# A change to a kernel

A Trainium2 kernel in raw Bass. Each change is traced through the code before it is run; then its result is given, and at the end why.

## The inputs

From the reference program:

~~~python
D_MODEL = 1024
BATCH = 1
SEQ = 256
DEPTH = 2
N_META = 16
GRID_W = 64
BLOCK = 128
FRONT_PAD = BLOCK - N_META
EPS = 1e-6
D_FF = 4 * D_MODEL
A_HEADS = 4
A_DK = 128
A_DV = 128
A_CHUNK = 64
A_CONV = 5
A_QKW = A_HEADS * A_DK
A_VW = A_HEADS * A_DV
B_HEADS = 8
B_KV = 2
B_HD = 64
B_WIN = 128
B_QW = B_HEADS * B_HD
B_KVW = B_KV * B_HD
C_HEADS = 8
C_KV = 2
C_HD = 128
C_QW = C_HEADS * C_HD
C_KVW = C_KV * C_HD
ROPE_THETA = 10000.0
MIX_AB = A_VW + B_QW
AB_SIZES = (A_QKW, A_QKW, A_VW, A_VW, 2 * A_HEADS, 2 * A_HEADS, B_QW, B_KVW, B_KVW)
IN_AB = sum(AB_SIZES)
IN_C = C_QW + 2 * C_KVW
N_MEM = 256
NEG_INF = -1e30
HEAD_DIM = 64
ROPE_DIM = HEAD_DIM // 4
ROPE_THETA_2 = 500000.0
A_HEADS_2 = 8
A_WIDTH = A_HEADS_2 * HEAD_DIM
MOBA_BLOCK = 256
MOBA_TOPK = 3
MOBA_QCHUNK = 32
B_GROUPS = 8
B_WIDTH = B_GROUPS * HEAD_DIM
GMLP_CHUNK = 128
GLA_HEADS = 4
GLA_DK = (D_MODEL // 2) // GLA_HEADS
GLA_DV = D_MODEL // GLA_HEADS
GLA_LOWRANK = 16
GLA_TAU = 16.0
GLA_CHUNK = 64
def setup_inputs(seed=0):
    out = dict(first_inputs(seed))
    for name, value in second_inputs(seed + 1).items():
        if name != "x":
            out[name + "_2"] = value
    return out
def setup_inputs(seed=0):
    import zlib
    import numpy as np
    out = dict(_drawn_inputs(seed))
    spreads = {}
    factors = {'attn_norm_g': 3.498,
     'a_out_norm_g': 5.881,
     'b_q_norm_g': 8.0,
     'b_k_norm_g': 8.0,
     'b_sink': 8.0,
     'c_q_norm_g': 8.0,
     'c_k_norm_g': 8.0,
     'norm_mix_2': 3.08,
     'norm_mem_q_2': 8.0,
     'norm_mem_kv_2': 8.0,
     'norm_ffn_2': 3.991,
     'ev_q_gain_2': 8.0,
     'ev_k_gain_2': 8.0,
     'ev_b_s_2': 8.0,
     'ev_ln_g_2': 8.0,
     'ev_ln_b_2': 8.0,
     'od_b_g_2': 8.0,
     'od_o_gain_2': 7.978,
     'xa_q_gain_2': 8.0,
     'xa_k_gain_2': 8.0}
    for name, (base, spread) in spreads.items():
        noise = np.random.default_rng([zlib.crc32(name.encode()), seed]).standard_normal(out[name].shape)
        drawn = base * np.exp(spread * noise) if base else spread * noise
        out[name] = jnp.asarray(drawn.astype(out[name].dtype))
    for name, factor in factors.items():
        out[name] = (out[name] * factor).astype(out[name].dtype)
    return out
~~~

## The kernel

This version passes the check below. Parts that the changes do not touch are left out, as marked.

~~~python
from contextlib import ExitStack
import numpy as np
import concourse.bass as bass
from concourse import mybir
F32, F32R, I32 = mybir.dt.float32, mybir.dt.float32r, mybir.dt.int32
ALU, ACT, AX = mybir.AluOpType, mybir.ActivationFunctionType, mybir.AxisListType
P = 128
D = 1024
KD = D // P
NMETA, SEQ, GRID_W = 16, 256, 64
T = NMETA + SEQ
REAL = slice(NMETA, T)
# ... lines 13 to 25 left out
TILE = 64
# ... lines 27 to 30 left out
def shape_constants():
# ... lines 32 to 57 left out
    col = np.concatenate([meta, np.tile(np.arange(GRID_W), SEQ // GRID_W)]).astype(np.float32)
# ... lines 59 to 69 left out
    for level in range(LEVELS):
        b = 1 << level
        row, col = i[:, None] % TILE, np.arange(TILE)[None, :]
# ... lines 73 to 151 left out
def program(nc, w, out):
# ... lines 153 to 155 left out
    with ExitStack() as ctx:
# ... lines 157 to 176 left out
        work = sb("work", [P, 2656])
        att = sb("att", [P, 2128])
        mx = sb("mx", [P, 14304])
# ... lines 180 to 184 left out
        def area(tensor, at, *shape):
            n = int(np.prod(shape))
            ap = tensor[:, at:at + n]
            if len(shape) == 2:
                ap = ap.rearrange("p (a b) -> p a b", a=shape[0])
            if len(shape) == 3:
                ap = ap.rearrange("p (a b c) -> p a b c", a=shape[0], b=shape[1])
            return ap
# ... lines 193 to 203 left out
        def col(name, k=0):
            c = LATE_ROWS[name] + k
            return late[:, c:c + 1]
        ff_z, ff_s, ff_a = area(work, 0, 2, T), area(work, 544, 2, T), area(work, 1088, 2, T)
        hn_sq, hn_r, hn_n, hn_t = area(work, 0, 2, 512), area(work, 1024, 2, T), area(work, 1568, 2, T), area(work, 2112, 2, T)
# ... lines 209 to 214 left out
        x_rows, meta_rows = area(mx, 0, 2, D), area(mx, 2 * D, D)
        gain_rows, late_rows = area(mx, 3 * D, P), area(mx, 3 * D + P, P)
        mem_rows = area(mx, 8192, 2, D)
        PAD = T + 4
        xa = area(mx, 0, 12, PAD)
        v_tok, k_tok = area(mx, 0, 3, 4, P), area(mx, 1536, 3, 4, P)
        za = area(mx, 3312, 4, T)
        qb, kb, kdup, vb = area(mx, 4400, 4, T), area(mx, 5488, T), area(mx, 5760, 2, T), area(mx, 6304, 3, P)
        qkv = area(mx, 6688, 12, T)
        o_delta = qkv[:, 8:12]
        inner = area(mx, 9952, 2176 + 2176)
        qe_f, qe_b = area(mx, 5488, 1152), area(att, 0, 1152)
        state = area(mx, 4400, 2, 4, P)
# ... lines 228 to 230 left out
        dm = {chain: area(work, BLOCK * r, BLOCK) for r, chain in enumerate(CHAINS)}
# ... lines 232 to 241 left out
        kdec = {(0, 0): area(a_lo_f32, 0, BLOCK), (2, 1): area(a_lo_f32, BLOCK, BLOCK),
                (1, 0): area(work, 4 * BLOCK, BLOCK), (1, 1): area(squares[:].rearrange("p a t -> p (a t)"), 0, BLOCK)}
# ... lines 244 to 248 left out
        head_sq, head_cos, head_sin = area(att, 0, 2, SEQ), area(mx, 3584, 2, SEQ), area(mx, 4096, 2, SEQ)
        turn_cos, turn_sin = area(mx, 0, 2, SEQ), area(mx, 512, 2, SEQ)
        pair_p, pair_pt = area(att, 0, 4, SEQ), area(att, 1024, 8, P)
        pair_m, pair_nm, pair_den, pair_inv = (area(small, 720 + 4 * i, 2, 2) for i in range(4))
        pair_sq = area(work, 1568, 2, 2 * SEQ)
# ... lines 254 to 261 left out
        qc, kc, vc = area(mx, 0, 8, SEQ), area(mx, 2048, 2, T), area(mx, 2592, 3, SEQ)
        xk, xv, xq = area(mx, 0, 8, SEQ), area(mx, 2048, 2, D), area(mx, 4096, 8, SEQ)
        mq, mk, mv = area(mx, 4096, 4, SEQ), area(mx, 5120, 4, SEQ), area(mx, 6144, 2, BLOCK)
        gu, gv, gt = area(mx, 7168, 4, SEQ), area(mx, 8192, 2, BLOCK), area(mx, 9216, 2, BLOCK)
        ws_rows, ws_t = gt, area(mx, 10240, 8, P)
        ln_g, ln_b, b_s = area(mx, 11264, BLOCK), area(mx, 11776, BLOCK), area(mx, 12288, 4, P)
        cos_m, sin_m = area(mx, 12800, SEQ), area(mx, 13056, SEQ)
        angle = area(att, 0, 4, SEQ)
        pos_i = area(mx, 13312, SEQ)
        lq, lk, lv, lr = area(mx, 4096, 4, SEQ), area(mx, 5120, 4, SEQ), area(mx, 6144, 2, D), area(mx, 8192, 8, SEQ)
        la, lo_t = area(mx, 10240, 4, SEQ), area(mx, 11264, 8, SEQ)
        wg1, wg2 = area(small, 300, KD, 16), area(mx, 13312, BLOCK)
        scan_keep = area(mx, 13824, SEQ)
# ... lines 275 to 277 left out
        q_ext, l_tmp, ks_t = area(work, 0, 4, 5 * 64), area(work, 1536, 4, SEQ), lo_t[:, 0:4]
        g_mu, g_var, l_dec = area(small, 16, 16), area(small, 32, 16), area(small, 48, 4, 4)
        out_rows = area(mx, 0, 2, D)
# ... lines 281 to 296 left out
        at_turned, at_copied, at_summed = sem("at_turned"), sem("at_copied"), sem("at_summed")
        query_squared, query_summed, query_scaled = sem("query_squared"), sem("query_summed"), sem("query_scaled")
        pair_scored, pair_max, pair_exp, pair_prob = sem("pair_scored"), sem("pair_max"), sem("pair_exp"), sem("pair_prob")
        pair_turned, pair_copied, pair_summed = sem("pair_turned"), sem("pair_copied"), sem("pair_summed")
# ... lines 301 to 307 stand in the diff
            "l_q l_qc l_qx l_off l_offc l_low l_lowc l_w_high l_w_low l_o l_oc l_qk l_scan rope_angle rope_sin silu_done silu_r ws_read "
            "ws_turned ").split()}
        landed_at, tile_at, wide, quarter_done, so_far = [], [0], [], [], [0, 0]
        for ph in phases.values():
# ... lines 312 to 321 left out
        def raw_quarter(b, q):
            slot = raw[:, b % 2]
            if wide[b]:
                slot = slot.rearrange("p (k two) n -> p k (two n)", two=2)
            n = (2 if wide[b] else 1) * P
            return slot[:, :, q * n:(q + 1) * n]
# ... lines 328 to 344 left out
        WINDOW_PAIRS, GATE_TILE = 8, 12
        WINDOW_UNITS = WINDOW_PAIRS + 1
# ... lines 347 to 358 left out
        conv_part, conv_pair, conv_four = area(mx, 9952, 2, T), area(mx, 9952 + 2 * T, 2, T), area(mx, 9952 + 4 * T, 2, 4, T)
        def delta_sums(h):
            return tile_bank[h][:, 0:T] if h < 3 else b5[:, 0:T]
# ... lines 362 to 372 stand in the diff
        EARLY_PARTS = 4
        def part_bank(t):
            return b6 if t < EARLY_PARTS else tile_bank[t % 4]
# ... lines 376 to 434 left out
        def delta_turns():
            for source in (8, 4):
                for m in range(3):
                    yield m, source
# ... lines 439 to 444 left out
        def _(sp):
# ... lines 446 to 448 left out
            def rows(target, at, n, source):
                sp.dma_start(target[at:at + n], source).then_inc(rows_in, 16)
            def late_parameters():
                R = LATE_ROWS
                rows(late_rows, R["conv"], 60, w["conv_w_a"].rearrange("o j (t p) -> (o j t) p", p=P))
# ... lines 454 to 462 left out
            def load(b, loads, g=None):
                if b >= 2:
                    sp.wait_ge(low_split, looped(4 * (b - 1), 4 * LOOP_BLOCKS, g))
                for into, width, source in loads:
                    chunks = source.shape[1]
                    slot = raw[:, b % 2]
                    if wide[b]:
                        target = slot.rearrange("p (k two) n -> p k (two n)", two=2)[:, 0:chunks]
                    else:
                        target = slot[:, 0:chunks, into:into + width]
                    sp.dma_start(target, source).then_inc(raw_in[b % 2], 16)
# ... lines 474 to 490 left out
        def _(pe):
# ... lines 492 to 739 left out
            def delta_keys(chain):
# ... lines 741 to 743 left out
                mm.then_inc(M["d_gk"], 1)
            def delta_queries(chain):
                s, e, n = tokens_of(chain)
                pe.wait_ge(M["d_diff"], prepared(chain))
                pe.wait_ge(M["d_egr"], prepared(chain))
# ... lines 749 to 861 left out
            def state_update(chain):
                n = tokens_of(chain)[2]
                pe.wait_ge(M["d_kdec"], KEY_DECAYS.index(chain) + 1)
# ... lines 865 to 894 left out
            def gated_delta():
                pe.wait_ge(M["d_copied"], 6)
# ... lines 897 to 1039 left out
            def turn_rows(banks, jobs):
# ... lines 1041 to 1043 left out
                for lo, rows, source in jobs:
                    mm = pe.transpose(banks[n % len(banks)][:, lo:lo + rows], source, ident[0:rows, 0:rows])
# ... lines 1046 to 1050 left out
            for k in range(KD):
# ... lines 1052 to 1054 left out
                for lo, rows, source in ((0, NMETA, meta_rows[0:NMETA, ks]), (NMETA, P, x_rows[:, 0, ks]), (NMETA + P, P, x_rows[:, 1, ks])):
                    mm = pe.transpose(chunk_bank(k)[:, lo:lo + rows], source, ident[0:rows, 0:rows])
# ... lines 1057 to 1089 left out
            mm.then_inc(M["ab_turned"], 1)
# ... lines 1091 to 1093 left out
            def window_scores(k):
                if k >= 1:
                    pe.wait_ge(at_biased, k)
                if k < WINDOW_PAIRS:
                    m, j = pair_of(k)
                    for i in range(2):
                        mm = pe.matmul((b4, b5)[i][:, 0:T], qb[pair_heads(i), j, slice(*TILES[m])], kdup[pair_heads(i), j // 2],
                                       start=True, stop=True)
                else:
                    pe.wait_ge(M["q_meta"], 1)
                    for g in range(2):
                        mm = pe.matmul(b4[pair_heads(g), 0:T], q_meta[64:128, 4 * g:4 * g + 4], kdup[64:128, g],
                                       start=True, stop=True)
                mm.then_inc(at_scored, 1)
# ... lines 1108 to 1138 left out
                mm.then_inc(at_summed, 1)
            def delta_sum(which):
                if which == KEYS:
                    pe.wait_ge(tile_read, tile_at[first_of("ab_out")])
# ... lines 1143 to 1149 stand in the diff
            turn_list = list(delta_turns())
            def delta_turn(i, m, source):
                s, e = TILES[m]
                if source == 4:
# ... lines 1154 to 1159 stand in the diff
                    mm = pe.transpose(tile_bank[i % 4][0:e - s, h * P:(h + 1) * P], qkv[:, source + h, s:e], ident)
                mm.then_inc(M["d_turned"], 1)
            def delta_decays():
                pe.wait_ge(M["d_gates"], 1)
                for c, (s, e) in enumerate(TILES):
                    n = e - s
                    for d in range(2):
                        mm = pe.matmul(tile_bank[3][0:n, 8 * c + 4 * d:8 * c + 4 * d + 4], table(("tri_f", "tri_b")[d])[0:n, 0:n],
# ... lines 1168 to 1184 stand in the diff
                    qkvz_tile(2 * k + 3)
                if k == 1:
                    pe.wait_ge(M["d_cum_read"], 1)
# ... lines 1188 to 1195 stand in the diff
                delta_turn(i, m, source)
            op[0] += WINDOW_UNITS
            window_ready = op[0]
            gated_delta()
# ... lines 1200 to 1428 left out
        def _(act):
            op, fin, step = [0], [0], [0]
            normed, product = (u_hi, u_lo), (a_hi, a_lo)
            def link(ins):
                step[0] += 1
                ins.then_inc(act_step, 1)
                act.wait_ge(act_step, step[0])
            def split_high(b, q, g=None):
# ... lines 1437 to 1442 left out
                act.activation(quarter(w_hi, b, q), raw_quarter(b, q), ACT.Copy).then_inc(high_split, 1)
# ... lines 1444 to 1451 left out
            def finish_chunk(k, norm, ready, ts, source=None):
# ... lines 1453 to 1456 left out
                act.activation(normed[0][:, k, ts], x, ACT.Copy, scale=gain(norm, k)).then_inc(operand_high, 1)
# ... lines 1458 to 1460 left out
                act.activation(squares[:, f % 2, ts], x, ACT.Square).then_inc(squared, 1)
# ... lines 1462 to 1469 left out
            def norm_steps(units, used=lambda v, i: (hn_scaled, v - 1), banks=(b4, b5)):
                base = hn[0]
                def square(i):
                    source, columns, _, tokens, wait = units[i]
# ... lines 1474 to 1477 left out
                    act.activation(hn_sq[:, v % 2, 0:columns], source, ACT.Square).then_inc(hn_squared, 1)
# ... lines 1479 to 1507 left out
            def query_square(target, source, wait):
# ... lines 1509 to 1512 left out
                act.activation(target, source, ACT.Square).then_inc(query_squared, 1)
# ... lines 1514 to 1517 left out
            def attention(units, between=None):
# ... lines 1519 to 1547 left out
                def result(i):
                    x, v = units[i], base + i
                    act.wait_ge(at_summed, v + 1)
                    act.activation(attention_out(product[0], x), attention_bank(x, v), ACT.Copy).then_inc(operand_high, 1)
# ... lines 1552 to 1579 left out
            def pair_result(v):
                m, j = EV_PAIRS[v]
                act.wait_ge(pair_summed, v + 1)
                act.activation(product[0][:, j, 16 + m * P:16 + (m + 1) * P], b7[:, 0:P], ACT.Copy).then_inc(operand_high, 1)
# ... lines 1584 to 1589 left out
            def mlp_relu(name, norm, ts):
                first, base, f0 = phases[name].first, op[0], ff[0]
                def up(b, unit, g=None):
                    for t in range(4):
                        act.wait_ge(ff_ready, looped(f0 + 4 * unit + t + 1, 4 * LOOP_UNITS, g))
                        act.activation(product[0][:, 4 * (unit % 2) + t, ts], ff_a[:, t % 2, ts], ACT.Copy).then_inc(operand_high, 1)
# ... lines 1596 to 1617 left out
            def mlp_swiglu(name, norm, ts):
                b, n = phases[name].first, ts.stop - ts.start
                for i in range(D_FF2 // HALF):
                    for t in range(4):
                        if t < 2:
                            act.wait_ge(tile_read, tile_at[b] + t + 1)
                            act.activation(ff_s[:, t, 0:n], ff_z[:, t, 0:n], ACT.Silu).then_inc(silu_ready, 1)
                        else:
                            ff[0] += 1
                            act.wait_ge(ff_ready, ff[0])
                            act.activation(product[0][:, 2 * (i % 4) + t - 2, ts], ff_a[:, t - 2, 0:n], ACT.Copy)\
# ... lines 1629 to 1638 left out
            def log_and_exp():
                nc.scalar.preload_act_table_set("natural_log_exp_and_others")
# ... lines 1641 to 1643 left out
            def first_high(k):
                act.wait_ge(turned, k + 2)
                act.activation(u_hi[:, k], chunk_bank(k)[:, 0:T], ACT.Copy, scale=gain("attn0", k)).then_inc(operand_high, 1)
                op[0] += 1
            def first_square(k):
# ... lines 1649 to 1653 left out
                act.activation(squares[:, f % 2], hidden[:, k], ACT.Square).then_inc(squared, 1)
# ... lines 1655 to 1673 left out
            for g in range(2):
                act.activation(kdup[0:64, g, 0:SEQ], kb[64 * g:64 * g + 64, REAL], ACT.Copy)
                act.activation(kdup[0:64, g, SEQ:T], kb[64 * g:64 * g + 64, 0:NMETA], ACT.Copy)
                ins = act.activation(kdup[64:128, g], kb[64 * g:64 * g + 64], ACT.Copy)
            ins.then_inc(M["kv_dup"], 1)
            for odd in range(2):
                ins = act.activation(q_meta[64:128, odd:8:2], qb[64 * odd:64 * odd + 64, :, 0:NMETA], ACT.Copy)
# ... lines 1681 to 1683 left out
            act.wait_ge(M["d_first"], 1)
# ... lines 1685 to 1687 left out
            act.activation(d_tmp2, d_tmp2, ACT.Ln, bias=ones[:, 0:1]).then_inc(M["d_gate_exp"], 1)
            def window_exponents(k):
                act.wait_ge(at_max, k + 1)
                if k >= 2:
                    act.wait_ge(at_prob, k - 1)
                for i in range(2 if k < WINDOW_PAIRS else 1):
                    logits = win_s[:, k % 2, SINK_KEYS * i:SINK_KEYS * i + SINK_KEYS]
                    ins = act.activation(logits, logits, ACT.Exp, bias=win_nm[:, k % 2, i:i + 1],
                                         accum_out=win_den[:, k % 2, i:i + 1])
                ins.then_inc(at_exp, 1)
            def window_copies(k):
# ... lines 1699 to 1701 left out
                if k < WINDOW_PAIRS:
                    act.activation(win_pt[:, 0:4], b6[:].rearrange("p (c q) -> p c q", q=P), ACT.Copy)
                    ins = act.activation(win_pt[0:2 * NMETA, 4], tile_bank[3][0:2 * NMETA, 0:P], ACT.Copy)
                else:
                    act.activation(win_pt[0:NMETA, 0], b6[0:NMETA, 0:P], ACT.Copy)
                    ins = act.activation(win_pt[:, 1:3], b6[:, P:3 * P].rearrange("p (c q) -> p c q", q=P), ACT.Copy)
                ins.then_inc(at_copied, 1)
            def window_result(k):
                act.wait_ge(at_summed, k + 1)
                if k < WINDOW_PAIRS:
                    m, j = pair_of(k)
                    ins = act.activation(product[0][:, 4 + j, slice(*TILES[m])], b7[:, 0:P], ACT.Copy)
                else:
                    ins = act.activation(product[0][:, 4:8, 0:NMETA], b7[:, 0:4 * NMETA].rearrange("p (c q) -> p c q", q=NMETA),
                                         ACT.Copy)
                ins.then_inc(operand_high, 1)
                op[0] += 1
            def delta_logs(which):
                act.wait_ge(M["d_qsum"], which + 1)
                for h in range(A_HEADS):
                    ins = act.activation(delta_r[which][:, h], delta_sums(h), ACT.Ln, bias=eps)
                ins.then_inc(M["d_ln"], 1)
                act.wait_ge(M["d_ln"], which + 1)
                act.activation(delta_r[which], delta_r[which], ACT.Exp, scale=-0.5).then_inc(M["d_rs"], 1)
            def next_split(c):
                split_high(ab + 1 + c // 4, c % 4)
# ... lines 1728 to 1745 stand in the diff
                    act.wait_ge(M["d_cum_read"], 1)
                    act.activation(necc[0:NMETA, 0], gcc[0:NMETA, 0], ACT.Exp)
                    act.activation(necc[:, 1:3], gcc[:, 1:3], ACT.Exp).then_inc(M["d_gate_exp"], 1)
                if k == 8:
                    delta_logs(KEYS)
                if k >= 1:
                    window_result(k - 1)
                if k < 6:
# ... lines 1754 to 1769 stand in the diff
            for i, (m, source) in enumerate(delta_turns()):
# ... lines 1771 to 1777 stand in the diff
                act.wait_ge(M["d_diff"], prepared(chain))
                act.activation(dm[chain][0:n, 0:4 * n], dm[chain][0:n, 0:4 * n], ACT.Exp).then_inc(M["d_dm"], 1)
                if chain in KEY_DECAYS:
                    ins = act.activation(kdf[0:n, c, dh], d_tmp[0:n, c, dh], ACT.Exp)
# ... lines 1782 to 1786 left out
                ins.then_inc(M["d_egr"], 1)
            def first_copy(level):
                for d in range(2):
                    act.wait_ge(M["f_w"], 2 * level)
                    act.activation(wt[0, d][0:NMETA], first_bank(d, 3)[0:NMETA], ACT.Copy, scale=-1.0).then_inc(M["f_w_copied"], 1)
            def gather_blocks(chain):
                act.wait_ge(M["d_nn"], prepared(chain))
                for block in tiles():
                    ins = act.activation(xt_tiles[chain][block], nn[chain][block].rearrange("p (h i) -> p h i", h=4)[:, :, block],
                                         ACT.Copy, scale=-1.0)
                ins.then_inc(M["d_blocks"], 1)
# ... lines 1798 to 1811 left out
            for level in range(1, TOP + 1):
                for chain in CHAINS:
# ... lines 1814 to 1816 left out
                    ins = act.activation(wt[chain][rows, 0:HALF], bank[rows, 0:HALF], ACT.Copy, scale=-1.0)
                    ins.then_inc(M["d_w_copied"], 1)
                if level == TOP - 1:
                    for r, chain in enumerate(CHAINS):
                        act.wait_ge(M["d_y"], r + 1)
                        for rows, cols in off_blocks(chain[1], 32):
                            at_ = cols.start % TILE
                            ins = act.activation(inverse(chain)[rows].rearrange("p (h i) -> p h i", h=4)[:, :, cols],
                                                 CHAIN_BANKS[chain][0][rows, 0:HALF].rearrange("p (h i) -> p h i", h=4)
                                                 [:, :, at_:at_ + 32], ACT.Copy)
# ... lines 1827 to 1831 left out
            for i, chain in enumerate(KEY_NORMS):
# ... lines 1833 to 1836 left out
                act.activation(wk[chain][:, 0:n], WK_BANKS[chain][:, 0:n], ACT.Copy, scale=-1.0).then_inc(M["d_wk_copied"], 1)
            act.wait_ge(M["d_o1"], 1)
            act.activation(o_delta[:, :, TILES[1][0]:TILES[1][1]], O_BANKS[1][:].rearrange("p (h i) -> p h i", h=4), ACT.Copy)\
                .then_inc(M["d_o_read"], 1)
            act.wait_ge(tile_read, tile_at[phases["ab_qkvz"].first] + 16)
            act.activation(za, za, ACT.Silu).then_inc(M["silu_r"], 1)
            log_and_exp()
            def gated_norms(units, chunk_of, fill=None, first=None):
                chunks, g0, per = list(chunk_of), gated[0], len(chunk_of) // len(units)
                def high(i):
                    for c in chunks[i * per:(i + 1) * per]:
                        gated[0] += 1
                        act.wait_ge(hn_gated, gated[0])
                        act.activation(product[0][:, c, gts], hn_t[:, (gated[0] - 1) % 2, 0:gts.stop - gts.start], ACT.Copy)\
# ... lines 1851 to 1869 left out
            def memory_square(k):
# ... lines 1871 to 1874 left out
                act.activation(squares[:, f % 2, 0:SEQ], memory[:, k], ACT.Square).then_inc(squared, 1)
# ... lines 1876 to 1907 left out
            for layer in range(2):
                def memory_operand(chunks=range(KD)):
                    for k in chunks:
                        act.activation(product[0][:, k, 0:SEQ], memory[:, k], ACT.Copy, scale=gain(f"memkv{layer}", k))\
# ... lines 1912 to 1919 left out
                if layer == 0:
# ... lines 1921 to 1950 left out
                    def gate_norm(k):
                        if k == 2:
                            act.wait_ge(M["g_stat"], 1)
                            act.wait_ge(M["ws_turned"], 2)
                            act.activation(gt, gv, ACT.Square).then_inc(M["g_sq"], 1)
# ... lines 1956 to 1977 left out
                else:
                    first = tile_at[phases["od_in"].first]
                    act.activation(wg1_hi, wg1, ACT.Copy).then_inc(M["l_w_high"], 1)
                    def linear_step(n):
# ... lines 1982 to 2010 left out
                        if n in (21, 22):
                            for h in range(2 * (n - 21), 2 * (n - 21) + 2):
                                act.wait_ge(M["l_o"], h + 1)
                                act.activation(lo_t[:, 2 * h:2 * h + 2], (b7, b4, b5, b6)[h][:].rearrange("p (r t) -> p r t", r=2),
                                               ACT.Copy).then_inc(M["l_oc"], 1)
# ... lines 2016 to 2019 left out
                    act.activation(lr, lr, ACT.Silu).then_inc(M["silu_r"], 1)
# ... lines 2021 to 2062 left out
        def _(dve):
            op, fin, step = [0], [0], [0]
            normed, product = (u_hi, u_lo), (a_hi, a_lo)
            def link(ins):
                step[0] += 1
                ins.then_inc(dve_step, 1)
                dve.wait_ge(dve_step, step[0])
# ... lines 2070 to 2083 left out
            def low_part(target, source, high):
                op[0] += 1
                dve.wait_ge(operand_high, op[0])
                dve.tensor_tensor(target, source, high.bitcast(F32), ALU.subtract).then_inc(operand_split, 1)
# ... lines 2088 to 2197 left out
                        dve.tensor_scalar(at_nm[q, s], at_m[q, s], x["scale"], -1.0, ALU.mult, ALU.mult).then_inc(at_max, 1)
# ... lines 2199 to 2344 left out
            dve.tensor_scalar(col("b_q"), col("b_q"), 64.0 ** -0.5, None, ALU.mult)
            link(dve.tensor_scalar(col("c_q"), col("c_q"), 128.0 ** -0.5, None, ALU.mult))
            dve.tensor_scalar(col("ev_q"), col("ev_q"), 64.0 ** -0.5, None, ALU.mult)
            xa_q, xa_k = (late[:, LATE_ROWS[name]:LATE_ROWS[name] + 4] for name in ("xa_q", "xa_k"))
            dve.scalar_tensor_tensor(xa_k, xa_k, 256.0 ** -0.5, xa_q, ALU.mult, ALU.mult).then_inc(turn_read, 1)
            full = slice(0, T)
            dve.memset(xa[:, :, 0:2], 0.0)
            dve.memset(hab, 0.0)
# ... lines 2353 to 2366 stand in the diff
                gt = tile_at[phases["ab_kvb"].first] + t
                if t == 1:
                    dve.wait_ge(tile_summed, gt + 1)
# ... lines 2370 to 2378 left out
            def qkvz_step(c):
                if c == 0:
                    split_low(ab, 2)
                dve.wait_ge(tile_summed, tile_at[ab] + c + 1)
                dve.tensor_tensor(za[:, c - GATE_TILE] if c >= GATE_TILE else xa[:, c, 2:2 + T], qkvz_bank(c)[:, 0:T], rs, ALU.mult)\
                    .then_inc(tile_read, 1)
                if c < 15:
                    split_low(ab + 1 + c // 4, c % 4 - 1)
            stream("ab_qb", project_qb)
            head_norms([([qb[:, i]], [col("b_q")], [qb[:, i]]) for i in range(4)] + [([kb], [col("b_k")], [kb])],
                       between=lambda i: kvb_step(i) if i < 3 else qkvz_step(0) if i == 4 else None)
            dve.wait_ge(M["ab_turned"], 1)
# ... lines 2391 to 2397 left out
            dve.tensor_copy(hab[:, 1:3], b7[:, 16:48].rearrange("p (m d) -> p m d", m=2)).then_inc(M["ab_turn_read"], 1)
# ... lines 2399 to 2401 left out
            dve.tensor_tensor(d_tmp, hab[:, :, 8:16], dt_bias.unsqueeze(1).to_broadcast([P, 3, 8]), ALU.add)\
                .then_inc(M["d_first"], 1)
            def window_logits(k):
                s = k % 2
                if k >= 2:
                    dve.wait_ge(at_turned, k - 1)
                if k < WINDOW_PAIRS:
                    m, j = pair_of(k)
                    dve.tensor_copy(win_s[:, s, 0:2 * SINK_KEYS:2 * SINK_KEYS - 1], sink[:, 2 * j:2 * j + 2])
                    dve.wait_ge(at_scored, k + 1)
                    for i in range(2):
                        distance = early_table(f"ndist{m}")[:, NMETA * (1 - i):NMETA * (1 - i) + T]
                        ins = dve.scalar_tensor_tensor(win_s[:, s, head_keys(i)], distance, 2.0 ** (-(2 * j + i + 1)),
                                                       (b4, b5)[i][:, 0:T], ALU.mult, ALU.add)
                    heads = 2
                else:
                    dve.tensor_copy(win_s[:, s, 0:1], sink_meta)
                    dve.wait_ge(at_scored, k + 1)
                    ins = dve.scalar_tensor_tensor(win_s[:, s, head_keys(0)], early_table("ndist0"), table("meta_slope"), b4[:, 0:T],
                                                   ALU.mult, ALU.add)
                    heads = 1
                ins.then_inc(at_biased, 1)
                dve.wait_ge(at_biased, k + 1)
                dve.tensor_reduce(win_nm[:, s, 0:heads], win_s[:, s, 0:heads * SINK_KEYS].rearrange("p (i c) -> p i c", i=heads),
                                  AX.X, ALU.max, negate=True).then_inc(at_max, 1)
            def window_normalise(k):
                s, heads = k % 2, 2 if k < WINDOW_PAIRS else 1
                dve.wait_ge(at_exp, k + 1)
                link(dve.reciprocal(win_inv[:, s, 0:heads], win_den[:, s, 0:heads]))
                for i in range(heads):
# ... lines 2432 to 2442 left out
            def delta_gates():
                dve.wait_ge(M["d_gate_exp"], 1)
                link(dve.tensor_scalar(beta, beta, 1.0, None, ALU.add))
                dve.reciprocal(beta, beta)
                dve.wait_ge(M["d_first"], 1)
                link(dve.scalar_tensor_tensor(d_tmp2, d_tmp, 0.0, d_tmp2, ALU.max, ALU.add))
                link(dve.tensor_scalar(d_tmp2, d_tmp2, -1.0, None, ALU.mult))
                dve.tensor_tensor(decay, d_tmp2, neg_a.unsqueeze(1).to_broadcast([P, 3, 8]), ALU.mult)\
                    .then_inc(M["d_gates"], 1)
# ... lines 2452 to 2483 stand in the diff
                return ap.rearrange("p (h i) -> p h i", h=4)
            def key_columns(chain):
                c, d = chain
                return tokens_of(chain)[2], c, slice(4 * d, 4 * d + 4)
            def differences(chain):
# ... lines 2489 to 2500 left out
                ins.then_inc(M["d_diff"], 1)
            def key_products(chain):
                n, c, dh = key_columns(chain)
                d = chain[1]
                dve.wait_ge(M["d_dm"], prepared(chain))
                if c:
                    dve.wait_ge(M["d_gk"], 1 if chain[0] == 2 else 2)
                else:
                    dve.wait_ge(M["d_egr"], prepared(FIRST[1]))
# ... lines 2510 to 2543 left out
            def turn_identity(chain):
                r = CHAINS.index(chain)
                dve.wait_ge(M["d_tiles"], r + 1)
                dve.wait_ge(M["d_blocks"], r + 1)
# ... lines 2548 to 2655 left out
            dve.tensor_scalar(turn_gain, table("swap_pairs"), col("c_q"), None, ALU.mult).then_inc(turn_gained, 1)
# ... lines 2657 to 2723 left out
            for layer in range(2):
# ... lines 2725 to 2747 left out
                if layer == 0:
# ... lines 2749 to 2783 left out
                    dve.tensor_scalar(turn_gain, table("swap_halves"), col("ev_q"), None, ALU.mult).then_inc(turn_gained, 1)
# ... lines 2785 to 2868 left out
                else:
# ... lines 2870 to 2885 left out
                    def linear_step(n):
# ... lines 2887 to 2890 left out
                        if n == 5:
                            dve.wait_ge(M["l_e1"], 1)
                            for h in range(4):
                                ins = dve.tensor_scalar(la[:, h], (b5, b4)[h // 2][:, h % 2 * SEQ:(h % 2 + 1) * SEQ],
                                                        col("od_b", h), None, ALU.add)
# ... lines 2896 to 2952 left out
                    head_norms([([lo_t[:, 2 * h + r] for r in range(2)], [col("od_o", 2 * h + r) for r in range(2)],
# ... lines 2954 to 2968 left out
                head_norms([([xk[:, 2 * h + r] for r in range(2)], [col("xa_k", 2 * layer + r) for r in range(2)],
# ... lines 2970 to 2979 left out
        def _(pool):
# ... lines 2981 to 2996 left out
            def misc(target, source):
                pool.dma_start(target, source).then_inc(misc_in, 16)
# ... lines 2999 to 3002 left out
            misc(wg1, w["od_w_g1_2"][0].rearrange("(k p) r -> p k r", p=P))
            steps = [0]
            def link(ins):
# ... lines 3006 to 3012 stand in the diff
                        pool.tensor_tensor(conv_part[:, (j + 1) % 2], xa[:, c, j + 1:j + 1 + T],
                                           col("conv", 12 * (j + 1) + c).to_broadcast([P, T]), ALU.mult)
                    part = given_part(c, j) if j < given_taps(c) else conv_part[:, j % 2]
                    ins = pool.tensor_tensor(qkv[:, c], qkv[:, c], part, ALU.add)
                    if j < 4:
                        link(ins)
                ins.then_inc(M["conv_done"], 1)
# ... lines 3020 to 3024 left out
            def decay_queries(chain):
                s, e, n = tokens_of(chain)
                q = by_head(decayed_queries(*chain))
                pool.wait_ge(M["d_egr"], prepared(chain))
                pool.tensor_tensor(q, q, qkv[:, 0:4, s:e], ALU.mult).then_inc(M["d_qe"], 1)
            def weigh_keys(target, chain, weights, done):
                (c, d), n = chain, tokens_of(chain)[2]
                pool.wait_ge(M["d_egr"], prepared(chain))
# ... lines 3033 to 3039 stand in the diff
            for chain in QUERY_DECAYS:
                decay_queries(chain)
            pool.wait_ge(M["d_gate_exp"], 2)
            pool.wait_ge(M["d_copied"], 6)
            for chain in KEY_NORMS:
                weigh_keys(kn, chain, necc, M["d_kn"])
            for chain in KEY_DECAYS:
                weigh_keys(kdec, chain, kdf, M["d_kdec"])
# ... lines 3048 to 3054 left out
            def later(target, source):
                pool.dma_start(target, source).then_inc(late_in, 16)
# ... lines 3057 to 3093 left out
~~~

## The check

Each version is built for the chip and then run in the instruction-level simulator with its race detector on. The run must end, and the outputs must be finite and agree with the reference within bounds. A version can fail by a data race, a semaphore race, a deadlock, NaN or inf, wrong values, a read of memory that it has not written, or a refusal by the build. The simulator fills memory that was never written with NaN and refuses most reads of bytes that still belong to an earlier tile.

## Change 1, to the kernel above

~~~diff
--- before.py
+++ after.py
@@ -301,7 +301,7 @@
         query_swapped, query_turned, turn_gained = sem("query_swapped"), sem("query_turned"), sem("turn_gained")
         dve_step, act_step, pool_step, out_sent = sem("dve_step"), sem("act_step"), sem("pool_step"), sem("out_sent")
         M = {n: sem(n) for n in (
-            "ab_turned ab_turn_read conv_given conv_done conv_last d_blocks d_copied d_cum d_cum_read d_diff d_dm d_egr d_first d_gate_exp d_gates d_gk d_kdec "
+            "ab_turned ab_turn_read conv_given conv_done delta_tanh d_blocks d_copied d_cum d_cum_read d_diff d_dm d_egr d_first d_gate_exp d_gates d_gk d_kdec "
             "d_kn d_kq d_ln d_n d_nn d_o1 d_o d_o_read d_qe d_rows d_s d_s_kept d_s_read d_tiles d_turned d_v d_vnew d_w d_w_copied d_wk "
             "d_wk_copied d_x d_x5 d_x6 d_xt d_y d_yt f_ready f_t f_w f_w_copied f_x f_xt f_y "
             "q_meta sink_meta d_sq d_qsum d_rs d_normed g_ln g_mixed g_n g_read g_sq g_stat gelu kv_dup l_att l_attc l_e1 l_exp l_gate l_ks "
@@ -362,11 +362,14 @@
         def given_taps(c):
             return 5 if c % 2 or c == 10 else 2
         def given_part(c, j):
-            return conv_four[:, c // 2 % 2, j - 1] if given_taps(c) == 5 else conv_pair[:, c // 2 % 2]
-        KEYS, QUERIES = 0, 1
-        delta_sq = {KEYS: area(work, 0, 4, T), QUERIES: area(mx, 9952, 4, T)}
+            slot = 0 if c == 11 else c // 2 % 2
+            return conv_four[:, slot, j - 1] if given_taps(c) == 5 else conv_pair[:, slot]
+        KEYS, QUERIES, VALUE_HEADS = 0, 1, 2
+        delta_sq = {KEYS: area(work, 0, 4, T), QUERIES: area(mx, 9952 + 12 * T, 4, T)}
         delta_r = {KEYS: area(work, 4 * T, 4, T), QUERIES: area(mx, 9952 + 4 * T, 4, T)}
-        delta_heads = {KEYS: qkv[:, 4:8], QUERIES: qkv[:, 0:4]}
+        delta_heads = {KEYS: qkv[:, 4:8], QUERIES: qkv[:, 0:4], VALUE_HEADS: qkv[:, 8:12]}
+        delta_tanh = {KEYS: area(work, 4 * T, 4, T), QUERIES: area(work, 4 * T, 4, T), VALUE_HEADS: area(mx, 9952, 4, T)}
+        SILU_TURN = {QUERIES: 1, KEYS: 2, VALUE_HEADS: 3}
         PREPARED = CHAINS[0:2] + FIRST + CHAINS[2:]
         CHAIN_BANKS = dict(zip(CHAINS, ((tile_bank[0], tile_bank[1]), (tile_bank[2], tile_bank[3]), (b4, b6), (b5, b7))))
         KEY_BANKS = {2: tile_bank[1], 1: tile_bank[3]}
@@ -1143,7 +1146,7 @@
                     pe.wait_ge(at_biased, WINDOW_PAIRS)
                 else:
                     pe.wait_ge(M["d_ln"], 1)
-                pe.wait_ge(M["d_sq"], which + 1)
+                pe.wait_ge(M["d_sq"], 2)
                 for h in range(A_HEADS):
                     mm = pe.matmul(delta_sums(h), ones, delta_sq[which][:, h], start=True, stop=True)
                 mm.then_inc(M["d_qsum"], 1)
@@ -1154,6 +1157,7 @@
                     pe.wait_ge(M["d_normed"], 1)
                 else:
                     pe.wait_ge(M["d_ln"], 2)
+                    pe.wait_ge(M["silu_done"], SILU_TURN[VALUE_HEADS])
                 if i >= 4:
                     pe.wait_ge(M["d_copied"], i - 3)
                 for h in range(A_HEADS):
@@ -1168,17 +1172,16 @@
                                        decay[0:n, c, 4 * d:4 * d + 4], start=True, stop=True)
                 mm.then_inc(M["d_cum"], 1)
             for k in range(WINDOW_UNITS + 1):
-                if k < WINDOW_UNITS and k != 7:
+                if k < 7:
                     window_scores(k)
-                if k < 7:
                     qkvz_tile(2 * k + 2)
+                if k == 6:
+                    window_scores(7)
                 if k == 0:
                     pe.wait_ge(M["ab_turn_read"], 1)
                 if k == 1:
                     pe.wait_ge(at_copied, 1)
                     delta_decays()
-                if k == 8:
-                    delta_sum(KEYS)
                 if k >= 1:
                     window_values(k - 1)
                 if k < 6:
@@ -1188,8 +1191,10 @@
                 if k < WINDOW_UNITS:
                     window_turn(k)
                 if k == 6:
-                    window_scores(7)
+                    window_scores(8)
                     qkvz_tile(15)
+                if k == 7:
+                    delta_sum(KEYS)
                 if k == 8:
                     delta_sum(QUERIES)
             for i, (m, source) in enumerate(turn_list):
@@ -1728,18 +1733,31 @@
             def conv_products(c):
                 act.wait_ge(tile_read, tile_at[ab] + c + 1)
                 if c >= 4:
-                    act.wait_ge(M["conv_done"], 8 if c == 10 else c - 3)
+                    act.wait_ge(M["conv_done"], {10: 8, 11: 10}.get(c, c - 3))
                 for j in range(given_taps(c)):
                     ins = act.activation(given_part(c, j) if j else qkv[:, c], xa[:, c, j:j + T], ACT.Copy,
                                          scale=col("conv", 12 * j + c))
                 ins.then_inc(M["conv_given"], 1)
+            def half_tanh(which):
+                act.wait_ge(M["conv_done"], 4 * SILU_TURN[which])
+                act.activation(delta_tanh[which], delta_heads[which], ACT.Tanh, scale=0.5).then_inc(M["delta_tanh"], 1)
+            def head_squares(which):
+                act.wait_ge(M["silu_done"], SILU_TURN[which])
+                act.activation(delta_sq[which], delta_heads[which], ACT.Square, scale=0.5).then_inc(M["d_sq"], 1)
+            nc.scalar.preload_act_table_set("exp_and_others")
             for k in range(WINDOW_UNITS + 1):
                 if k == 0:
                     next_split(1)
                 if k < 6:
                     conv_products(2 * k)
-                if k < WINDOW_UNITS:
+                if k < 7:
                     window_exponents(k)
+                if k == 3:
+                    half_tanh(QUERIES)
+                if k == 4:
+                    head_squares(QUERIES)
+                if k == 6:
+                    head_squares(KEYS)
                 if k < 6:
                     next_split(2 * k + 2)
                 if k == 2:
@@ -1754,16 +1772,16 @@
                     next_split(2 * k + 3)
                 if k < 5:
                     conv_products(2 * k + 1)
-                if k == 7:
-                    act.wait_ge(M["silu_done"], 1)
-                    for which in (KEYS, QUERIES):
-                        act.activation(delta_sq[which], delta_heads[which], ACT.Square).then_inc(M["d_sq"], 1)
+                if k == 5:
+                    half_tanh(KEYS)
                 if k < WINDOW_UNITS:
                     window_copies(k)
                 if k == 6:
-                    act.wait_ge(M["conv_done"], 11)
-                    act.wait_ge(M["conv_last"], 1)
-                    act.activation(qkv, qkv, ACT.Silu).then_inc(M["silu_done"], 1)
+                    window_exponents(7)
+                    conv_products(11)
+                    window_exponents(8)
+                if k == 7:
+                    half_tanh(VALUE_HEADS)
                     log_and_exp()
                 if k == 8:
                     delta_logs(QUERIES)
@@ -1771,7 +1789,7 @@
                 n = TILES[m][1] - TILES[m][0]
                 act.wait_ge(M["d_turned"], i + 1)
                 act.activation((v_tok if source == 8 else k_tok)[0:n, m], tile_bank[i % 4][0:n, 0:4 * P].rearrange(
-                    "p (h d) -> p h d", h=4), ACT.Copy).then_inc(M["d_copied"], 1)
+                    "p (h d) -> p h d", h=4), ACT.Copy, scale=0.5 if source == 8 else 1.0).then_inc(M["d_copied"], 1)
             def decays(chain):
                 (c, d), n = chain, tokens_of(chain)[2]
                 dh = slice(4 * d, 4 * d + 4)
@@ -2353,14 +2371,6 @@
             link(dve.memset(xa[:, :, PAD - 2:PAD], 0.0))
             rms_ready()
             ab = phases["ab_qkvz"].first
-            def last_conv():
-                link(dve.tensor_scalar(qkv[:, 11], xa[:, 11, 0:T], col("conv", 11), None, ALU.mult))
-                for j in range(1, 5):
-                    ins = dve.scalar_tensor_tensor(qkv[:, 11], xa[:, 11, j:j + T], col("conv", 12 * j + 11), qkv[:, 11],
-                                                   ALU.mult, ALU.add)
-                    if j < 4:
-                        link(ins)
-                ins.then_inc(M["conv_last"], 1)
             def project_qb(i, t, gt):
                 scaled(qb[:, t], t, gt, full)
             def kvb_step(t):
@@ -2452,32 +2462,44 @@
             def delta_norm(which):
                 heads = delta_heads[which].rearrange("p h t -> p (h t)")
                 dve.wait_ge(M["d_rs"], which + 1)
-                dve.scalar_tensor_tensor(heads, heads, P ** -0.5 if which == QUERIES else 1.0,
+                dve.scalar_tensor_tensor(heads, heads, 0.5 * P ** -0.5 if which == QUERIES else 0.5,
                                          delta_r[which].rearrange("p h t -> p (h t)"), ALU.mult, ALU.mult)\
                     .then_inc(M["d_normed"], 1)
+            def double_silu(which):
+                dve.wait_ge(M["delta_tanh"], SILU_TURN[which])
+                dve.scalar_tensor_tensor(delta_heads[which], delta_tanh[which], 1.0, delta_heads[which], ALU.add, ALU.mult)\
+                    .then_inc(M["silu_done"], 1)
             dve.wait_ge(M["sink_meta"], 1)
             for k in range(WINDOW_UNITS + 1):
-                if k < WINDOW_UNITS:
+                if k < 7:
                     window_logits(k)
-                if k < 8:
                     qkvz_step(2 * k + 1)
+                if k == 7:
+                    window_logits(8)
                 if k < WINDOW_UNITS:
                     window_normalise(k)
+                if k == 6:
+                    window_logits(7)
+                if k == 7:
+                    qkvz_step(15)
+                if k == 8:
+                    double_silu(VALUE_HEADS)
                 if k == 1:
                     dve.wait_ge(M["d_cum"], 1)
                     dve.tensor_copy(gcc[0:NMETA, 0], tile_bank[3][0:NMETA, 0:8])
                     dve.tensor_copy(gcc[:, 1:3], tile_bank[3][:, 8:24].rearrange("p (c h) -> p c h", c=2)).then_inc(M["d_cum_read"], 1)
                 if k < 7:
                     qkvz_step(2 * k + 2)
-                if k == 8:
-                    delta_norm(KEYS)
                 if k >= 1:
                     window_low(k - 1)
                 if k == 0:
                     delta_gates()
+                if k == 3:
+                    double_silu(QUERIES)
                 if k == 5:
-                    last_conv()
+                    double_silu(KEYS)
                 if k == 8:
+                    delta_norm(KEYS)
                     delta_norm(QUERIES)
             dve.wait_ge(M["d_cum_read"], 1)
             def by_head(ap):
@@ -3006,7 +3028,7 @@
                 steps[0] += 1
                 ins.then_inc(pool_step, 1)
                 pool.wait_ge(pool_step, steps[0])
-            for c in range(11):
+            for c in range(12):
                 pool.wait_ge(M["conv_given"], c + 1)
                 for j in range(1, 5):
                     if given_taps(c) <= j + 1 < 5:
@@ -3033,7 +3055,8 @@
                 pool.tensor_tensor(by_head(target[chain][0:n]), k_tok[0:n, c],
                                    weights[0:n, c, 4 * d:4 * d + 4].unsqueeze(2).to_broadcast([n, 4, P]), ALU.mult)\
                     .then_inc(done, 1)
-            pool.wait_ge(M["conv_done"], 11)
+            pool.wait_ge(M["conv_done"], 12)
+            pool.wait_ge(M["d_qsum"], 2)
             pool.wait_ge(tile_read, tile_at[phases["ab_qkvz"].first] + 16)
             for chain in CHAINS:
                 identity_tiles(chain)
~~~

### Trace

1. The hunks in order.
 - Semaphores: `conv_last` becomes `delta_tanh`; the count is unchanged.
 - Areas: `given_part` slot for c=11; `delta_sq[QUERIES]` moves to mx 9952+12T; new `delta_tanh` areas in work and mx; new `SILU_TURN`.
 - PE: `delta_sum` waits d_sq 2; `delta_turn` waits silu_done 3; window scores 7 and 8 and `delta_sum(KEYS)` are issued earlier.
 - ACT: conv 11 is added, tanh and squares replace Silu, a table preload is added, exponents 7 and 8 move to k=6, and the v copies are scaled by 0.5.
 - DVE: `last_conv` goes, `double_silu` comes, norms are scaled by 0.5, and logits 7, logits 8 and qkvz 15 move.
 - Pool: 12 convolutions, and waits on conv_done 12 and d_qsum 2.

2. Areas, with T=272. qkv is mx 6688..9952, conv_part 9952..10496, conv_pair 10496..11040, and conv_four 11040..13216 (two slots of 1088). New `delta_sq[QUERIES]` is 9952+3264=13216 to 14304, exactly the end of mx `[P, 14304]`. It is clear of conv_four, so it may be written while convolutions run. `delta_tanh[VALUE_HEADS]` covers conv_part and conv_pair; `delta_r[QUERIES]` covers conv_four slot 0. In work, `delta_sq[KEYS]` is 0..1088, while both other tanh areas and `delta_r[KEYS]` share 1088..2176.

3. Does c=11 overwrite parts still being read? `given_taps(11)` is 5 and its slot is 0. Slot 0 was last used by c=9, and `{10: 8, 11: 10}` waits for ten convolutions, so c=9 is done. c=10 is in slot 1, last used by c=7, and waits for 8. At c=5, the wait for 2 covers c=1, the earlier user of slot 0. On ACT the order is 0,1,...,9,10 (k=5), then 11 (k=6), so conv_given counts match Pool's `c + 1`. For c=11, tile_read ab+12 comes from `qkvz_step(11)` at DVE k=5. With 5 taps given, Pool makes no product of its own for c=11. Closed.

4. Sharing of work 1088..2176. Tanh of QUERIES is written at ACT k=3 and read by `double_silu(QUERIES)` (silu_done 1). ACT waits for silu_done 1 in `head_squares(QUERIES)` at k=4, before `half_tanh(KEYS)` at k=5. `delta_logs(KEYS)` writes `delta_r[KEYS]` only after d_qsum 1; PE reaches that after d_sq 2, hence after silu_done 2, hence after the KEYS tanh was read. Closed. Whether a window buffer lies in work before k=7 is in left-out lines. The old code wrote 0..1088 at k=7 and 1088..2176 at k=8, with window units still in flight, which points away from an overlap.

5. Tanh of VALUE_HEADS waits for conv_done 4*3=12, so no Pool access of conv_part or conv_pair remains. `delta_r[QUERIES]` is written at ACT k=8, after that same wait. Pool's `identity_tiles` target is left out; the added `pool.wait_ge(M["d_qsum"], 2)` puts it after PE has read both squares areas, the new 13216..14304 included. The old version wrote squares at 9952..11040 with no such wait, so the tiles cannot have covered that part.

6. Arithmetic. x·(1+tanh(x/2)) is twice Silu. Squares with `scale=0.5` give Silu². The norm multiplies by 0.5 (with P**-0.5 for queries), and v_tok is copied with 0.5 when source is 8. k_tok is read after the norm, with 1.0. All three factors of two are removed. In the printed code qkv 8:12 has no reader of unhalved values besides the turns; o_delta reuses the bytes later.

7. Read after write on DVE: `delta_norm` rereads heads that `double_silu` wrote, and the Trainium skill's Vector engine page warns that the drain does not make this safe. The chain silu_done, d_sq, d_qsum, d_ln, d_rs stands between, so it is semaphore-ordered. `double_silu` reads Pool's qkv through conv_done to ACT to delta_tanh. Closed.

8. ACT tables. `exp_and_others` holds exp and tanh by the Trainium skill's ScalarE page; Copy is listed filler, and Square is a cheap function for which that page's excerpt of the set does not print the name. The build places a load where one is missing, so values hold. Ln returns only after `log_and_exp()` at k=7, which follows all nine exponents and the last tanh.

9. Deadlock at k=6, the densest place. PE: scores(6), tile 14, scores(7) (at_biased 7, from logits(6)), values(5), turn(6), scores(8) (at_biased 8), tile 15. DVE: logits(6), qkvz 13, normalise(6), logits(7) (at_turned 6, at_scored 8), qkvz 14, low(5). ACT: exponents(6), squares(KEYS) (silu_done 2, from DVE k=5), result(5), copies(6), exponents(7), conv 11, exponents(8). logits(7) needs scores(7), which needs only logits(6). low(5) needs result(5), which needs values(5), issued after scores(7). logits(8) at DVE k=7 needs at_turned 7 and at_scored 9; turn(6) needs normalise(6), and scores(8) needs logits(7). exponents(8) needs at_max 9 and at_prob 7. No cycle.

10. k=3 and k=5. DVE ends k=3 waiting for delta_tanh 1; ACT issues it after exponents(3), which needs only logits(3), plus conv_done 4, whose products went out at k=1. At k=5 the KEYS tanh follows result(4), which needs values(4) on PE; conv_done 8 was fed by k=3. Both are met.

11. k=7 and 8. PE: values(6), turn(7), delta_sum(KEYS) needing tile_read 16. DVE reaches `qkvz_step(15)` after normalise(7), which needs at_exp 8 from ACT k=6. ACT copies(7) needs turn(7), then conv_done 12. DVE k=8: normalise(8), double_silu(VALUE_HEADS), low(7), both norms. ACT k=8: logs(KEYS), result(7), copies(8), logs(QUERIES). PE k=8: values(7), turn(8), delta_sum(QUERIES) needing d_ln 1. The norms wait for d_rs 2, and nothing that PE or ACT needs for it stands behind the norms on DVE.

12. PSUM and window slots. KEYS sums go to tile_bank 0..2 and b5; tile_read 16 frees the tiles, and at_biased 8 covers logits(7), the last read of b5, since unit 8 uses only b4. QUERIES sums wait for the KEYS Ln reads; turns wait for d_ln 2. Slot 0 for unit 8: logits(8) waits for at_turned 7, so unit 6 is through with win_s, and normalise(6) is earlier on DVE.

13. Semaphore counts: silu_done (DVE), delta_tanh and d_sq (ACT) each have one incrementing engine, in order 1, 2, 3 matching SILU_TURN. `pe.wait_ge(M["d_sq"], 2)` is right because QUERIES now squares first. d_normed 1 is still KEYS. v_tok and k_tok overwrite xa only after silu_done 3, thus after conv_done 12. The removed conv_last wait and its increment go together.

14. No fault is found. The riskiest new access is the VALUE_HEADS tanh over conv_part and conv_pair, closed by the wait on conv_done 12. What remains open is left-out tenants of work and of mx 13216..14304 before k=7. The forecast is a pass.

Verdict before the run: it passes the check (chance of passing: 82 in 100).

### Result

The version passed the check. It also gave the right result on a Trainium2 chip.

## Why change 1 passed

A near version failed with a data race:

~~~text
RaceCondition: Single-core race (core 0)
READ(mx) without proper synchronization with prior op WRITE(mx) which is Pool instruction #86, but this READ is only synchronized with Pool instructions through #81.
Prior Instruction I-19533 :  PL Memset out=[dt.float32@mx_set+12768:[[14304, 128], [1, 512]]] mode=Const constant=0 
Current Instruction I-1195 :  PE Matmult wait:S[d_sq]>=2 out=[dt.float32@ps0_set:[[512, 128], [1, 272]]] in=[dt.float32@mx_set+13216:[[14304, 128], [1, 272]], dt.float32@cst_set+128:[[1963, 128], [1, 128]]] start_tensor_calc=True stop_tensor_calc=True tile_size=(128, 128) tile_position=(0, 0) 
~~~

From that version to this one:

~~~diff
--- before.py
+++ after.py
@@ -3057,4 +3057,5 @@
                     .then_inc(done, 1)
             pool.wait_ge(M["conv_done"], 12)
+            pool.wait_ge(M["d_qsum"], 2)
             pool.wait_ge(tile_read, tile_at[phases["ab_qkvz"].first] + 16)
             for chain in CHAINS:
~~~

The riskiest point is the move of `delta_sq[QUERIES]` to `area(mx, 9952 + 12 * T, 4, T)`, columns 13216 to 14304. The message shows a Pool memset of 512 columns from 12768, ending at 13280. It therefore overlaps the first 64 columns of head 0, which the named PE matmul reads from 13216. The memset most likely belongs to `identity_tiles`, whose body is not printed.

Without the added line, Pool passed on `conv_done` 12 and `tile_read`. Neither follows the query sums: PE issues those at k=8, after `d_ln` 1. ACT's squares (k=4) precede its `conv_products(11)` (k=6), so the memset came after the squares were issued and could zero them before PE read them. The message says that the read is synchronised with Pool only through #81, while the memset is #86.

`pool.wait_ge(M["d_qsum"], 2)` closes this. PE raises `d_qsum` on the last matmul of the KEYS group, then of the QUERIES group. Matmuls complete in program order (TensorE skill page), so at 2 both squares areas have been read. The rule comes from the code and the message: a write by another engine into reused columns must wait for a semaphore raised after the last read. The kernel before the change kept these squares at 9952 to 11040, clear of this memset. No chip run of the near version is shown.

The trace in hindsight. Step 5 decided it: the added wait "puts it after PE has read both squares areas, the new 13216..14304 included". That is the order the near version lacked.

One false detail is in step 13: "one incrementing engine, in order 1, 2, 3" does not hold for `d_sq`, since `head_squares` is called only for QUERIES and KEYS and the count ends at 2. The wait for 2 is still right. Step 14 also called the VALUE_HEADS tanh the riskiest new access, but the fault that the near version showed lay in the moved query squares, which step 5 had closed.

Steps 4, 5 and 6 rested partly on left-out lines: tenants of work, the target of `identity_tiles`, and readers of the value heads. Step 8 left Square's table membership open. The pass, and the right result on the chip, settle the doubts of steps 4, 6 and 14 for this version.

To carry over. When a change moves a buffer to new columns of a shared area, list every later writer of those columns, and check that each is ordered, by a wait or an explicit drain, after the buffer's last read, not merely after its write.
